# A change to a kernel

A Trainium2 kernel in raw Bass. Each change is traced through the code before it is run; then its result is given, and at the end why.

## The inputs

From the reference program:

~~~python
D_MODEL = 1024
BATCH = 1
SEQ = 256
DEPTH = 2
SSD_EXPAND = 2
SSD_INNER = SSD_EXPAND * D_MODEL
SSD_HEAD_DIM = 64
SSD_HEADS = SSD_INNER // SSD_HEAD_DIM
SSD_GROUPS = 4
SSD_STATE = 128
SSD_CONV = 5
SSD_CHUNK = 128
SSD_CONV_CH = SSD_INNER + 2 * SSD_GROUPS * SSD_STATE
DIFF_HEAD_DIM = 64
DIFF_HEADS = D_MODEL // (2 * DIFF_HEAD_DIM)
DIFF_WIDTH = DIFF_HEADS * 2 * DIFF_HEAD_DIM
Q_BLOCK = 128
ROPE_THETA = 10000.0
MEM_TOKENS = 256
CROSS_HEADS = 4
CROSS_HEAD_DIM = D_MODEL // CROSS_HEADS
CROSS_WIDTH = CROSS_HEADS * CROSS_HEAD_DIM
N_BRANCH = 3
IN_COLS = (SSD_INNER + SSD_CONV_CH + 2 * SSD_HEADS + 4 * DIFF_WIDTH
           + 2 * CROSS_WIDTH + N_BRANCH * D_MODEL)
DEEPNORM_ALPHA = (2 * DEPTH) ** 0.25
DEEPNORM_BETA = (8 * DEPTH) ** -0.25
NORM_EPS = 1e-5
N_META = 16
CONV_GROUPS = 8
CONV_GROUP_DIM = 64
D_CONV = CONV_GROUPS * CONV_GROUP_DIM
CONV_WIDTH = 3
MLA_HEADS = 8
QK_NOPE = 64
QK_ROPE = 32
V_HEAD = 64
Q_LORA = 256
KV_LORA = 128
NEG_INF = -1e30
def setup_inputs(seed=0):
    out = dict(first_inputs(seed))
    for name, value in second_inputs(seed + 1).items():
        if name != "x":
            out[name + "_2"] = value
    return out
def setup_inputs(seed=0):
    import zlib
    import numpy as np
    out = dict(_drawn_inputs(seed))
    spreads = {}
    factors = {'mem': 6.403,
     'conv_b': 8.0,
     'd_skip': 8.0,
     'ssd_norm_w': 8.0,
     'diff_lam': 8.0,
     'diff_norm_w': 8.0,
     'w_mem_kv': 6.037,
     'w_br_cross': 6.103,
     'gate_b': 8.0,
     'ln_g': 3.697,
     'ln_b': 3.611,
     'mix_b_gate_2': 8.0,
     'q_norm_g_2': 8.0,
     'kv_norm_g_2': 8.0}
    for name, (base, spread) in spreads.items():
        noise = np.random.default_rng([zlib.crc32(name.encode()), seed]).standard_normal(out[name].shape)
        drawn = base * np.exp(spread * noise) if base else spread * noise
        out[name] = __import__('jax').numpy.asarray(drawn.astype(out[name].dtype))
    for name, factor in factors.items():
        out[name] = (out[name] * factor).astype(out[name].dtype)
    return out
~~~

## The kernel

This version passes the check below. Parts that the changes do not touch are left out, as marked.

~~~python
import math
from contextlib import ExitStack
import concourse.bass as bass
from concourse import mybir
import numpy as np
F32 = mybir.dt.float32
F32R = mybir.dt.float32r
I32 = mybir.dt.int32
ACT = mybir.ActivationFunctionType
ALU = mybir.AluOpType
AXX = mybir.AxisListType.X
ds = bass.ds
P = 128
D = 1024
KT = D // P
DEPTH = 2
SEQ = 256
META = 16
TOK2 = META + SEQ
TOK_TILES = [(0, 128), (128, 128), (256, 16)]
SSD_INNER, SSD_HEADS, GROUPS, HEADS_PER_GROUP = 2048, 32, 4, 8
# ... lines 22 to 33 left out
SUB = 4
# ... lines 35 to 37 left out
D_FF = 2816
FT = D_FF // P
# ... lines 40 to 45 left out
PB_CONVB, PB_NORM, PB_GATE, PB_LNG, PB_LNB, PB_DNW = 0, 24, 40, 64, 72, 80
PB_ROWS = 81
PA_ROWS = CONV_TAPS * CONV_TILES
PC_LNG, PC_LNB, PC_GATE, PC_CONV, PC_QN, PC_KVN = 0, 24, 48, 64, 76, 78
PC_ROWS = 79
K_ID = 0
K_MU = K_ID + P
K_ML = K_MU + 2 * P
K_ONES = K_ML + 2 * P
K_MEAN = K_ONES + P
# ... lines 56 to 62 left out
K_EPS = K_INV + 1
K_SUB = K_EPS + 2
K_COLS = K_SUB + P
PARAM_LOADS = 1 + DEPTH * 18
RAW = 2
# ... lines 68 to 73 stand in the diff
A_H, B_H, C_H, D_H = 0, 32, 64, 76
BASE2_Q, BASE2_H = DEPTH * L1_Q, SETUP_H + DEPTH * L1_H
L2_Q, L2_H = 46, 92
DN_Q = 11
M1_Q, M3_Q, M4_Q, M5_Q, F2_Q = 17, 21, 25, 27, 29
M1_H, M3_H, M4_H, M5_H, F2_H = 26, 34, 54, 62, 66
# ... lines 80 to 121 left out
def build(nc, a):
    ctx = ExitStack()
    with ctx:
        def sb(name, shape, dt=F32):
            return ctx.enter_context(nc.sbuf_tensor(name, shape, dt))
# ... lines 127 to 132 left out
        w_hi = sb("w_hi", [P, PARTS, KT, P], F32R)
        w_lo = sb("w_lo", [P, PARTS, KT, P], F32R)
        const = sb("const", [P, K_COLS])
        xT = sb("xT", [P, KT, TOK2])
        x_hi = sb("x_hi", [P, KT, TOK2], F32R)
        x_lo = sb("x_lo", [P, KT, TOK2], F32R)
        mem_hi = sb("mem_hi", [P, KT, SEQ], F32R)
# ... lines 140 to 144 left out
        scratch, scratch_r = overlaid("scratch", [P, SCRATCH])
        pa_all = sb("pa_all", [P, DEPTH, PA_ROWS])
# ... lines 147 to 152 stand in the diff
        skip = sb("skip", [P, DEPTH, 16])
        cosT = sb("cosT", [P, SEQ])
        sinT = sb("sinT", [P, SEQ])
# ... lines 156 to 160 left out
        norm_bias = sb("norm_bias", [P, KT])
        stats = sb("stats", [P, 64])
        ps = [ctx.enter_context(nc.psum_tensor(f"ps{i}", [P, 512], F32)) for i in range(8)]
        def view(buf, at, n, w):
            return buf[:, at:at + n * w].rearrange("p (n w) -> p n w", w=w)
        ident = const[:, K_ID:K_ID + P]
# ... lines 167 to 178 left out
        lat_sq = view(big, 1024 + 8 * TOK2, 3, TOK2)
        y_conv = view(big, FT * TOK2, 4, TOK2)
# ... lines 181 to 186 stand in the diff
            def __call__(self, n, w):
                v = view(scratch, self.at, n, w)
# ... lines 189 to 191 left out
        cut = Cut()
# ... lines 193 to 197 left out
        cut = Cut()
        conv_in = cut(6, SEQ + 4)
# ... lines 200 to 211 left out
        cut = Cut()
# ... lines 213 to 221 left out
        cut = Cut(8192)
        part = cut(6, SEQ)
        m_sum = cut(2, SEQ)
        cut = Cut()
# ... lines 226 to 231 stand in the diff
        b_in, c_in, cu = cut(4, TOK2), cut(4, TOK2), cut(4, TOK2 + 4)
        lat_raw, lat, lat_rs = cut(3, TOK2), cut(3, TOK2), cut(3, TOK2)
# ... lines 234 to 238 left out
        out_tok = view(big, 0, 2, D)
# ... lines 240 to 242 left out
        wr = [sem(f"weights_in{i}") for i in range(RAW)]
        hi_ready = sem("weights_hi_ready")
        lo_ready = sem("weights_lo_ready")
        gd = sem("tile_done")
# ... lines 247 to 262 stand in the diff
            return w.rearrange("l (k p) c -> l p k c", p=P)
# ... lines 264 to 269 left out
        def _(sp):
# ... lines 271 to 332 left out
            def feed_forward(l, Q, up, down):
                with sp.Fori(0, FT // 2) as i:
                    for u in range(2):
                        cols(Q + i, u, l, up, u * D_FF + i * 256)
                with sp.Fori(0, 2) as i:
                    for u in range(6):
                        cols(Q + i * 3 + DN_Q, u, l, down, (u // 3) * 256 + i * 512, (u % 3) * 8, DOWN_KT[u % 3])
            with sp.Fori(0, DEPTH) as l:
# ... lines 341 to 346 left out
                with sp.Fori(0, 4) as i:
# ... lines 348 to 352 left out
                    sp.dma_start(w_ukv, wcols("w_ukv_2", l, 0, 1, i * 256, 256)).then_inc(S["mla_weights"], 16)
# ... lines 354 to 356 left out
                        unit(L + i + M4_Q, u, l, (0, 4, 0, 2 * P, "w_br_conv_2", 0, c), (4, 4, 0, 2 * P, "w_br_mla_2", 0, c))
# ... lines 358 to 377 stand in the diff
            with pool.Fori(0, DEPTH) as l:
                pool.memset(y_sum, 0.0)
                with pool.Fori(0, 4 * GROUPS // 2) as p:
                    for t in range(2):
                        pool.drain()
# ... lines 383 to 389 stand in the diff
            mm = pe.matmul
            def bank(T, k):
                pe.wait_ge(gf[k % 2], T + k // 2 + 1)
# ... lines 393 to 398 left out
            def read(T, k):
                pe.wait_ge(gf[k % 2], T + k // 2 + 2)
            def split(Q, p):
                pe.wait_ge(lo_ready, 4 * Q + p + 1 + LO_CREDIT)
            def passes(out, s, j, x, xj, first, last):
                wh, wl, xh, xl = w_hi[:, s, j, :], w_lo[:, s, j, :], x[0][:, xj, :], x[1][:, xj, :]
                mm(out, wh, xh, start=first, stop=False)
                mm(out, wh, xl, start=False, stop=False)
                return mm(out, wl, xh, start=False, stop=last)
            def proj(Q, T, k, p, x, n=SEQ, j0=0, nk=KT):
                bank(T, k)
                split(Q, p)
                for j in range(j0, j0 + nk):
                    m = passes(ps[k % 2][:, 0:n], p % PARTS, j, x, j, j == j0, j == j0 + nk - 1)
                return m.then_inc(gd, 1)
            x1 = (x_hi[:, :, META:TOK2], x_lo[:, :, META:TOK2])
# ... lines 415 to 435 stand in the diff
            def turn(srcs):
                nonlocal k
                pe.wait_ge(gf[k % 2], k // 2 + 1)
# ... lines 439 to 457 left out
            tri_le, tri_ge = mu[:, 0:P], ml[:, P:2 * P]
# ... lines 459 to 469 stand in the diff
                    for d, t, parts in ((0, 0, ((tri_le, 0),)), (0, 1, ((ones, 0), (tri_le, 1))),
                                        (1, 1, ((tri_ge, 1),)), (1, 0, ((ones, 1), (tri_ge, 0)))):
                        c = slice(d * SSD_HEADS, (d + 1) * SSD_HEADS)
# ... lines 473 to 478 left out
                    mm(rows_out[:, P:SEQ], a_tok[:, 1, fwd], tri_le, start=False, stop=True)
                    mm(rows_out[:, SEQ:2 * SEQ], a_tok[:, 1, bwd], ml, start=True, stop=False)
                    mm(rows_out[:, SEQ:SEQ + P], a_tok[:, 0, bwd], tri_ge, start=False, stop=True).then_inc(S["row_done"], 1)
# ... lines 482 to 492 stand in the diff
                        pe.wait_ge(S["cum_ready"], l + 1)
                        pe.wait_ge(S["row_ready"], l + 1)
# ... lines 495 to 635 left out
                def project_out(Q, T, NL, x, n, merged):
                    pe.wait_ge(S["merged_ready"], merged + 3)
                    for o in range(2):
                        bank(T, o)
                        split(Q, o)
                        for j in range(KT - 2):
                            passes(ps[o][:, 0:n], o, j, x, j, j == 0, False)
                    pe.wait_ge(S["merged_ready"], merged + 4)
                    for o in range(2):
# ... lines 645 to 680 stand in the diff
                for n in range(4):
                    for u in range(3):
                        for o in range(2):
                            if u == 0:
                                bank(T + FT, 2 * n + o)
                            p = 6 * n + 2 * u + o
                            split(Q + DN_Q, p)
                            if n == o == 0:
                                pe.wait_ge(S["h_ready"], f * FT + 8 * u + DOWN_KT[u])
                            for j in range(DOWN_KT[u]):
# ... lines 691 to 716 stand in the diff
                mm(ps[2][:, 0:TOK2], ones, lat_sq[:, 1, :], start=False, stop=True)
                mm(ps[3][:, 0:TOK2], ones, lat_sq[:, 2, :], start=True, stop=True).then_inc(S["lsum_done"], 1)
                read(T, 3)
# ... lines 720 to 776 left out
                with pe.Fori(0, 2) as i:
                    pe.wait_ge(S["mla_ready"], l * 4 + 5)
                    Q, T = L + i + M4_Q, LH + i * 4 + M4_H
                    for p in range(4):
                        proj(Q, T, 2 * p, p, y2, TOK2, 0, 4)
# ... lines 782 to 795 stand in the diff
                return act.activation(out, in_, f, **kw)
            def copy(out, in_, scale=1.0):
                return act.activation(out, in_, ACT.Copy, scale=scale)
            def done(T, k):
                act.wait_ge(gd, T * 2 + k + 1)
            def split(Q, p):
                if p % 2 == 0:
                    act.wait_ge(wr[p // 2 % RAW], (Q + p // PARTS + 1) * UNIT_INC)
                copy(w_hi[:, p % PARTS, :, :], raw[:, p // 2 % RAW, :, (p % 2) * P:(p % 2 + 1) * P]).then_inc(hi_ready, 1)
# ... lines 805 to 810 stand in the diff
                for h in range(2):
                    act.wait_ge(S["centred"], NL * 2 + h + 1)
                    t = slice(2 * h, 2 * h + 2)
                    fn(squares[:, t, 0:n], xT[:, t, c], ACT.Square).then_inc(S["sq_ready"], 1)
# ... lines 815 to 828 stand in the diff
            taps, pb_, pc_ = [t[:, :, :].rearrange("p l n -> p (l n)") for t in (pa_all, pb_all, pc_all)]
# ... lines 830 to 837 left out
            for f in range(KT):
                done(0, k)
                copy(mem_hi[:, f, :], ps[k % 2][:, 0:SEQ]).then_inc(S["mem_hi_ready"], 1)
                k += 1
# ... lines 842 to 847 stand in the diff
            m.then_inc(S["sel_ready"], 1)
            act.wait_ge(S["lam_dot"], 1)
            fn(stats[:, 4:8], stats[:, 0:4], ACT.Exp).then_inc(S["lam_exp"], 1)
# ... lines 851 to 864 left out
            with act.Fori(0, DEPTH) as l:
                L, LH = l * L1_Q, l * L1_H + SETUP_H
                for g in range(GROUPS):
                    Q, T, G = L + g * 4 + A_Q, LH + g * 8 + A_H, l * GROUPS + g
                    def conv_tanh(j):
# ... lines 870 to 872 left out
                        fn(xbc_t[:, j % 2, :], xbc[:, j, :], ACT.Tanh).then_inc(S["conv_tanh"], 1)
                    zeros = view(const, K_CAUS2, 6, 2)
                    copy(conv_in[:, :, 0:2], zeros)
# ... lines 876 to 882 stand in the diff
                           bias=pb_[:, ds(l * PB_ROWS + first + PB_CONVB, 1)]).then_inc(S["first_tap"], 1)
# ... lines 884 to 943 left out
                    def evac(k, out, scale=1.0):
                        done(T, k)
                        copy(out, ps[k % 2][:, 0:SEQ], scale).then_inc(gf[k % 2], 1)
# ... lines 947 to 999 left out
                for c in range(8):
# ... lines 1001 to 1003 left out
                    copy(y_hi[:, 4 * c:4 * c + 4, :], y_all[:, 4 * c:4 * c + 4, :]).then_inc(S["y_hi_ready"], 1)
                with act.Fori(0, 4) as i:
                    Q, T = L + i * 2 + C_Q, LH + i * 3 + C_H
                    for p, k in ((4, 0), (5, 1), (6, 0), (7, 1), (8, 2), (9, 3), (10, 4), (11, 5)):
# ... lines 1008 to 1022 stand in the diff
                        fn(ff_t[:, j, :], ps[j][:, 0:TOK2], ACT.Tanh, scale=0.5).then_inc(S["ff_tanh"], 1)
                        split(Q + i, j + 4)
                    for j in range(2):
# ... lines 1026 to 1032 stand in the diff
                        square(T + FT, 4, TOK2)
                        square(T + FT, 5, TOK2)
                    n, u, o = r // 6, r % 6 // 2, r % 2
                    if u < 2:
# ... lines 1037 to 1053 stand in the diff
                evac(T, 3, kr_raw[0:QD, :], m=QD)
                split(Q, 7)
# ... lines 1056 to 1103 left out
                with act.Fori(0, 2) as i:
                    Q, T = L + i + M4_Q, LH + i * 4 + M4_H
                    for j in range(2):
                        for p in (2 * j, 2 * j + 1):
# ... lines 1108 to 1126 stand in the diff
            taps, pb_, pc_ = [t[:, :, :].rearrange("p l n -> p (l n)") for t in (pa_all, pb_all, pc_all)]
            def done(T, k):
                v.wait_ge(gd, T * 2 + k + 1)
            def read(T, k):
                v.wait_ge(gf[k % 2], T + k // 2 + 2)
            hh_f, conv_f, mla_f = h_hi.bitcast(F32), y2_hi[:, 0:4, :].bitcast(F32), y2_hi[:, 4:8, :].bitcast(F32)
            xh_f, wh_f = x_hi[:, :, :].bitcast(F32), w_hi[:, :, :, :].bitcast(F32)
            def flat(x):
                return x.rearrange("p a s -> p (a s)")
            def wide(x, n):
                return x.unsqueeze(1).to_broadcast([P, n, x.shape[1]])
# ... lines 1138 to 1140 left out
            def split(Q, p):
                v.wait_ge(hi_ready, 4 * Q + p + 1)
                tt(w_lo[:, p % PARTS, :, :], raw[:, p // 2 % RAW, :, (p % 2) * P:(p % 2 + 1) * P], wh_f[:, p % PARTS, :, :],
                   ALU.subtract).then_inc(lo_ready, 1)
# ... lines 1145 to 1147 left out
            for f in range(KT):
                v.wait_ge(S["mem_hi_ready"], f + 1)
                tt(mem_lo[:, f, :], ps[f % 2][:, 0:SEQ], mem_hi[:, f, :].bitcast(F32), ALU.subtract).then_inc(gf[f % 2], 1)
            for h in range(2):
                v.wait_ge(S["x_hi_ready"], 4 * h + 4)
                x_rest(h)
# ... lines 1154 to 1159 stand in the diff
            v.tensor_reduce(stats[:, 0:2 * DEPTH], lam_tmp.rearrange("p l (a c) -> p (l a) c", a=4)[:, 0:2 * DEPTH, :], AXX,
                            ALU.add).then_inc(S["lam_dot"], 1)
            v.wait_ge(S["lam_exp"], 1)
# ... lines 1163 to 1192 left out
            def sum_tile(T, NL, o, scale, n):
                if o == 0:
                    v.wait_ge(S["x_full"], NL + 1)
                done(T, o)
                c, p = slice(TOK2 - n, TOK2), ps[o % 2][:, 0:n]
                if o < SUB:
# ... lines 1199 to 1239 stand in the diff
            with v.Fori(0, DEPTH) as l:
# ... lines 1241 to 1425 left out
                with v.Fori(0, 4) as i:
# ... lines 1427 to 1440 left out
                    v.wait_ge(S["merged_hi"], l * 4 + i + 1)
                    tt(x_lo[:, ds(i * 2, 2), META:TOK2], m_sum, xh_f[:, ds(i * 2, 2), META:TOK2], ALU.subtract).then_inc(S["merged_ready"], 1)
                for o in range(KT):
# ... lines 1444 to 1475 stand in the diff
                for k in range(5):
# ... lines 1477 to 1575 left out
                for o in range(KT):
# ... lines 1577 to 1585 stand in the diff
        "w_uq_2", "kv_norm_g_2", "w_ukv_2", "w_br_conv_2", "w_br_mla_2", "w_o_2", "ffn2_w_up_2", "ffn2_w_down_2",
        "ln_g_2", "ln_b_2"]
# ... lines 1588 to 1594 stand in the diff
        arrays[f"in_{name}"] = v
# ... lines 1596 to 1602 left out
~~~

## The check

Each version is built for the chip and then run in the instruction-level simulator with its race detector on. The run must end, and the outputs must be finite and agree with the reference within bounds. A version can fail by a data race, a semaphore race, a deadlock, NaN or inf, wrong values, a read of memory that it has not written, or a refusal by the build. The simulator fills memory that was never written with NaN and refuses most reads of bytes that still belong to an earlier tile.

## Change 1, to the kernel above

~~~diff
--- before.py
+++ after.py
@@ -68,6 +68,7 @@
 PARTS = 4
 UNIT_INC = 32
 LO_CREDIT = 3
+WARM = 30
 SETUP_H = 15
 L1_Q, L1_H = 42, 80
 A_Q, B_Q, C_Q, D_Q = 0, 16, 32, 40
@@ -147,6 +148,8 @@
         pb_all = sb("pb_all", [P, DEPTH, PB_ROWS])
         pc_all = sb("pc_all", [P, DEPTH, PC_ROWS])
         w_dt = sb("w_dt", [P, DEPTH, KT, 2 * SSD_HEADS])
+        w_dt_hi = sb("w_dt_hi", [P, DEPTH, KT, 2 * SSD_HEADS], F32R)
+        w_dt_lo = sb("w_dt_lo", [P, DEPTH, KT, 2 * SSD_HEADS], F32R)
         dt_bias = sb("dt_bias_b", [P, DEPTH, 64])
         neg_a = sb("neg_a", [P, DEPTH, 64])
         skip_all = sb("skip_all", [P, DEPTH, SSD_HEADS])
@@ -181,6 +184,7 @@
         y2_lo = view(big_r, FT * TOK2, 8, TOK2)
         gate1 = view(gates, 0, 24, SEQ)
         gate2 = view(gates, 0, 16, TOK2)
+        out_bank = (ps[0], ps[1], ps[5], ps[6])
         class Cut:
             def __init__(self, at=0):
                 self.at = at
@@ -226,6 +230,7 @@
         part2, m_sum2 = cut(4, TOK2), cut(2, TOK2)
         cut = Cut()
         squares = cut(KT, TOK2)
+        x_sum, off_sum, sq_sum = cut(2, TOK2), cut(1, TOK2)[:, 0, :], cut(2, TOK2)
         off2, rstd, rstd_in = cut(1, TOK2)[:, 0, :], cut(1, TOK2)[:, 0, :], cut(1, TOK2)[:, 0, :]
         ff_t, ff_g, ff_h = cut(2, TOK2), cut(2, TOK2), cut(2, TOK2)
         cut = Cut()
@@ -247,16 +252,16 @@
         gf = [sem(f"bank_free{i}") for i in range(2)]
         out_done = sem("out_done")
         params_in = sem("params_in")
-        names = ("x_hi_ready mem_hi_ready rope_ready x_ready dt_done dt_pre dt_exp a_ready row_done row_hi row_ready cum_ready sel_ready first_tap conv_acc "
+        names = ("dt_hi_ready dt_lo_ready x_hi_ready mem_hi_ready rope_ready x_ready dt_done dt_pre dt_exp a_ready row_done row_hi row_ready cum_ready sel_ready first_tap conv_acc "
                  "conv_tanh conv_ready xs_turned xdt_ready cb_done bc_done expo_ready decay_ready w_ready y_done "
                  "y_gated y_squared sq_added ssq_done ssd_var ssd_rs ssd_ready "
                  "rot_done qk_ready s_done s_max p_ready mix_ready mix_turned mixT_ready pv_done o_squared osum_done "
                  "o_var o_rsq att_ready dg_tanh cg_tanh cs_done cs_max cp_ready cn_ready "
                  "cturned cT_ready cpv_done cross_ready "
-                 "y_hi_ready y_split merged_sum merged_hi merged_ready mean_done centred sq_ready off_done off_squared var_done var_ready rstd_ready ln_scaled bias_ready x_full "
+                 "y_hi_ready y_split merged_sum merged_hi merged_ready mean_done centred x_summed off_summed sq_summed sq_ready off_done off_squared var_done var_ready rstd_ready ln_scaled bias_ready x_full "
                  "ff_tanh h_hi_ready h_ready down_part mla_weights conv2_made mla_hi lat_squared lsum_done lvar_ready lrs_ready lat_ready "
                  "krot_done kr_ready qrot_done q_ready s2_done s2_masked s2_max "
-                 "lam_dot lam_exp nega_exp angles_ready p2_ready p2_norm p2_turned p2T_ready pv2_done mla_ready out_ready")
+                 "lam_dot lam_exp nega_exp angles_ready p2_ready p2_norm p2_turned p2T_ready pv2_done mla_ready x_out out_turned out_copied_act out_copied_dve")
         S = {n: sem(n) for n in names.split()}
         block = ctx.enter_context(nc.Block())
         def rows(w):
@@ -358,20 +363,21 @@
                 for u in range(4):
                     cols(L + M5_Q, u, l, "w_o_2", u * 256)
                 feed_forward(l, L + F2_Q, "ffn2_w_up_2", "ffn2_w_down_2")
-            for slot in range(RAW):
-                sp.wait_ge(lo_ready, 4 * (BASE2_Q + DEPTH * L2_Q) + 2 * slot + 1)
-                sp.sem_inc(wr[slot], UNIT_INC)
-            for t in range(2):
-                for b in range(2):
-                    sp.wait_ge(gf[b], BASE2_H + DEPTH * L2_H + t + 2)
-                sp.dma_start(a["out"][0, t * P:(t + 1) * P, :], out_tok[:, t, :]).then_inc(out_done, 16)
-            sp.wait_ge(out_done, 32)
+            sp.wait_ge(S["out_copied_act"], 1)
+            sp.dma_start(a["out"][0, 0:P, 0:512], out_tok[:, 0, 0:512]).then_inc(out_done, 16)
+            sp.wait_ge(S["out_copied_dve"], 1)
+            sp.dma_start(a["out"][0, P:2 * P, 0:512], out_tok[:, 1, 0:512]).then_inc(out_done, 16)
+            sp.wait_ge(S["out_copied_act"], 2)
+            sp.dma_start(a["out"][0, 0:P, 512:D], out_tok[:, 0, 512:D]).then_inc(out_done, 16)
+            sp.wait_ge(S["out_copied_dve"], 2)
+            sp.dma_start(a["out"][0, P:2 * P, 512:D], out_tok[:, 1, 512:D]).then_inc(out_done, 16)
+            sp.wait_ge(out_done, 64)
         @block.gpsimd
         def _(pool):
             def add_bias(NL, n):
                 pool.wait_ge(S["bias_ready"], NL + 1)
+                pool.wait_ge(S["x_ready"], NL * KT + KT + KT)
                 for o in range(KT):
-                    pool.wait_ge(S["x_ready"], NL * KT + KT + o + 1)
                     x = xT[:, o, TOK2 - n:TOK2]
                     m = pool.tensor_tensor(x, x, norm_bias[:, o:o + 1].to_broadcast([P, n]), ALU.add)
                 m.then_inc(S["x_full"], 1)
@@ -383,7 +389,7 @@
                         pool.wait_ge(S["y_squared"], l * 16 + p * 2 + t + 1)
                         pool.tensor_tensor(y_sum, y_sum, y_sq[:, t, :], ALU.add).then_inc(S["sq_added"], 1)
                 add_bias(l, SEQ)
-            with pool.Fori(0, 3 * DEPTH) as n:
+            with pool.Fori(0, 3 * DEPTH - 1) as n:
                 add_bias(n + DEPTH, TOK2)
         @block.tensor
         def _(pe):
@@ -415,21 +421,51 @@
             x2 = (x_hi, x_lo)
             mem = (mem_hi, mem_lo)
             y1, y2, hidden = (y_hi, y_lo), (y2_hi, y2_lo), (h_hi, h_lo)
-            def mean_part(T, o, n):
+            def first_three(Q, T, x, ready, n):
+                for o in range(2):
+                    bank(T, o)
+                for o in range(3):
+                    split(Q, o)
+                outs = (ps[0][:, 0:n], ps[1][:, 0:n], ps[6][:, 0:n])
+                for j in range(KT):
+                    pe.wait_ge(S["x_hi_ready"], ready + j + 1)
+                    for o, out in enumerate(outs):
+                        mm(out, w_hi[:, o, j, :], x[0][:, j, :], start=(j == 0), stop=False)
+                    for o, out in enumerate(outs):
+                        mm(out, w_lo[:, o, j, :], x[0][:, j, :], start=False, stop=False)
+                    pe.wait_ge(S["x_ready"], ready + j + 1)
+                    for o, out in enumerate(outs):
+                        m = mm(out, w_hi[:, o, j, :], x[1][:, j, :], start=False, stop=(j == KT - 1))
+                        if j == KT - 1:
+                            m.then_inc(gd, 1)
+            def mean_tiles(NL, n):
+                pe.wait_ge(S["x_summed"], NL + 1)
+                mm(ps[2][:, 0:n], const[:, K_SUB:K_SUB + P], x_sum[:, 0, 0:n], start=True, stop=True).then_inc(S["mean_done"], 1)
+            def off_first(NL, n):
+                pe.wait_ge(S["off_summed"], NL + 1)
+                mm(ps[4][:, 0:n], const[:, K_MEAN:K_MEAN + P], off_sum[:, 0:n], start=True, stop=False)
+            def square_first(NL, n):
+                pe.wait_ge(S["sq_summed"], NL + 1)
+                mm(ps[3][:, 0:n], const[:, K_MEAN:K_MEAN + P], sq_sum[:, 0, 0:n], start=True, stop=False)
+            def off_part(T, o, n):
                 read(T, o)
-                m = mm(ps[2][:, 0:n], const[:, K_SUB:K_SUB + P], xT[:, o, TOK2 - n:TOK2], start=(o == 0), stop=(o == SUB - 1))
-                if o == SUB - 1:
-                    m.then_inc(S["mean_done"], 1)
+                m = mm(ps[4][:, 0:n], const[:, K_MEAN:K_MEAN + P], xT[:, o, TOK2 - n:TOK2], start=False, stop=(o == KT - 1))
+                if o == KT - 1:
+                    m.then_inc(S["off_done"], 1)
             def square_part(NL, o, n):
-                pe.wait_ge(S["sq_ready"], NL * 6 + (o // 2 + 1 if o < SUB else o - 1))
-                m = mm(ps[3][:, 0:n], const[:, K_MEAN:K_MEAN + P], squares[:, o, 0:n], start=(o == 0), stop=(o == KT - 1))
+                pe.wait_ge(S["sq_ready"], NL * 6 + o - 1)
+                m = mm(ps[3][:, 0:n], const[:, K_MEAN:K_MEAN + P], squares[:, o, 0:n], start=False, stop=(o == KT - 1))
                 if o == KT - 1:
                     m.then_inc(S["var_done"], 1)
-            def off_part(T, o, n):
-                read(T, o)
-                m = mm(ps[4][:, 0:n], const[:, K_MEAN:K_MEAN + P], xT[:, o, TOK2 - n:TOK2], start=(o == SUB), stop=(o == KT - 1))
-                if o == KT - 1:
-                    m.then_inc(S["off_done"], 1)
+            def keep_warm(count):
+                for j in range(count):
+                    mm(ps[7][:, 0:SEQ], mem_hi[:, j % KT, 0:P], mem_hi[:, j % KT, :], start=True, stop=True)
+            def last_sums(T, NL, n):
+                off_part(T, 6, n)
+                square_part(NL, 6, n)
+                off_part(T, 7, n)
+                square_part(NL, 7, n)
+                keep_warm(WARM)
             pe.wait_ge(tabs_in, 16)
             pe.wait_ge(inputs_in, 32)
             k = 0
@@ -459,11 +495,15 @@
             with pe.Fori(0, DEPTH) as l:
                 L, LH = l * L1_Q, l * L1_H + SETUP_H
                 def dt_tiles():
-                    pe.wait_ge(S["x_full"], l + 1)
+                    pe.wait_ge(S["dt_lo_ready"], 1)
                     for t in range(2):
+                        out = ps[2 + t][:, 0:64]
                         for j in range(KT):
-                            m = mm(ps[2 + t][:, 0:64], xT[:, j, META + t * P:META + (t + 1) * P],
-                                   w_dt[:, ds(l, 1), j, :].rearrange("p a c -> p (a c)"), start=(j == 0), stop=(j == KT - 1))
+                            xh, xl = [x[:, j, META + t * P:META + (t + 1) * P] for x in (x_hi, x_lo)]
+                            wh, wl = [w[:, ds(l, 1), j, :].rearrange("p a c -> p (a c)") for w in (w_dt_hi, w_dt_lo)]
+                            mm(out, xh, wh, start=(j == 0), stop=False)
+                            mm(out, xh, wl, start=False, stop=False)
+                            m = mm(out, xl, wh, start=False, stop=(j == KT - 1))
                         m.then_inc(S["dt_done"], 1)
                 def cumulate():
                     pe.wait_ge(S["a_ready"], l + 1)
@@ -482,11 +522,10 @@
                 for g in range(GROUPS):
                     Q, T, G = L + g * 4 + A_Q, LH + g * 8 + A_H, l * GROUPS + g
                     if g == 0:
-                        pe.wait_ge(S["x_ready"], l * KT + KT)
-                    for k in range(9):
+                        first_three(Q, T, x1, l * KT, SEQ)
+                        dt_tiles()
+                    for k in range(3 if g == 0 else 0, 9):
                         proj(Q, T, k, k, x1)
-                        if g == 0 and k == 1:
-                            dt_tiles()
                     if g == 0:
                         cumulate()
                     if g == 0:
@@ -645,36 +684,17 @@
                         for j in range(KT - 2, KT):
                             m = passes(ps[o][:, 0:n], o, j, x, j, False, j == KT - 1)
                         m.then_inc(gd, 1)
-                    for o in range(KT):
-                        if o >= 2:
-                            proj(Q, T, o, o, x, n)
-                        if 0 < o <= SUB:
-                            mean_part(T, o - 1, n)
-                        if o == 6:
-                            for k in range(SUB):
-                                square_part(NL, k, n)
-                            off_part(T, 4, n)
-                            off_part(T, 5, n)
-                    for k in (4, 5):
-                        square_part(NL, k, n)
-                    for k in (6, 7):
-                        off_part(T, k, n)
-                    for k in (6, 7):
-                        square_part(NL, k, n)
+                    for o in range(2, KT):
+                        proj(Q, T, o, o, x, n)
+                        if o == 4:
+                            mean_tiles(NL, n)
+                    off_first(NL, n)
+                    square_first(NL, n)
+                    last_sums(T, NL, n)
                 project_out(L + D_Q, LH + D_H, l, x1, SEQ, l * 4)
-            def first_pair(Q, T, x, ready):
-                for o in range(2):
-                    bank(T, o)
-                    split(Q, o)
-                for j in range(KT):
-                    pe.wait_ge(S["x_ready"], ready + j + 1)
-                    m = [passes(ps[o][:, 0:TOK2], o, j, x, j, j == 0, j == KT - 1) for o in range(2)]
-                for o in range(2):
-                    m[o].then_inc(gd, 1)
             def feed_forward(f, Q, T, NL):
-                first_pair(Q, T, x2, NL * KT)
-                for k in (2, 3):
-                    proj(Q, T, k, k, x2, TOK2)
+                first_three(Q, T, x2, NL * KT, TOK2)
+                proj(Q, T, 3, 3, x2, TOK2)
                 with pe.Fori(0, FT // 2 - 1) as i:
                     for k in range(4):
                         proj(Q + i + 1, T + i * 2 + 2, k, k, x2, TOK2)
@@ -691,26 +711,17 @@
                                 k = 8 * u + j
                                 m = passes(ps[o][:, 0:TOK2], p % PARTS, j, hidden, k, k == 0, k == FT - 1)
                             m.then_inc(S["down_part"] if u < 2 else gd, 1)
-                        for o in (2 * n - 2, 2 * n - 1):
-                            if u == 0 and 0 <= o < SUB:
-                                mean_part(T + FT, o, TOK2)
-                            if u == 0 and o >= SUB:
-                                off_part(T + FT, o, TOK2)
-                            if u == 1 and o >= SUB:
-                                square_part(NL, o, TOK2)
-                        if u == 0 and n == 3:
-                            for o in range(SUB):
-                                square_part(NL, o, TOK2)
-                for o in (6, 7):
-                    off_part(T + FT, o, TOK2)
-                for o in (6, 7):
-                    square_part(NL, o, TOK2)
-            with pe.Fori(0, DEPTH) as l:
+                        if n == 2 and u == 0:
+                            mean_tiles(NL, TOK2)
+                off_first(NL, TOK2)
+                square_first(NL, TOK2)
+                last_sums(T + FT, NL, TOK2)
+            for l in range(DEPTH):
                 L, LH, NL = l * L2_Q + BASE2_Q, l * L2_H + BASE2_H, l * 3 + DEPTH
                 feed_forward(l * 2, L, LH, NL)
                 Q, T = L + M1_Q, LH + M1_H
-                first_pair(Q, T, x2, NL * KT + KT)
-                for k in range(2, 6):
+                first_three(Q, T, x2, NL * KT + KT, TOK2)
+                for k in range(3, 6):
                     proj(Q, T, k, k, x2, TOK2)
                 pe.wait_ge(S["lat_squared"], l + 1)
                 mm(ps[2][:, 0:TOK2], ones, lat_sq[:, 0, :], start=True, stop=False)
@@ -782,14 +793,12 @@
                         proj(Q, T, 2 * p + 1, p, y2, TOK2, 4, 4)
                 project_out(L + M5_Q, LH + M5_H, NL + 1, x2, TOK2, l * 4 + 4 * DEPTH)
                 feed_forward(l * 2 + 1, L + F2_Q, LH + F2_H, NL + 2)
-            pe.wait_ge(S["x_full"], 4 * DEPTH + 1)
-            T = BASE2_H + DEPTH * L2_H
-            for k in range(4):
-                pe.wait_ge(gf[k % 2], T + k // 2 + 1)
-                t, h = k // 2, k % 2
-                for j in range(4):
-                    m = pe.transpose(ps[k % 2][:, j * P:(j + 1) * P], xT[:, 4 * h + j, META + t * P:META + (t + 1) * P], ident)
-                m.then_inc(gd, 1)
+            for j in range(KT):
+                pe.wait_ge(S["x_out"], j + 1)
+                for t in range(2):
+                    m = pe.transpose(out_bank[2 * (j // 4) + t][:, j % 4 * P:(j % 4 + 1) * P], xT[:, j, META + t * P:META + (t + 1) * P], ident)
+                    if j % 4 == 3:
+                        m.then_inc(S["out_turned"], 1)
         @block.scalar
         def _(act):
             def fn(out, in_, f, **kw):
@@ -805,6 +814,8 @@
             def split_after(Q, T, k, p):
                 done(T, k)
                 split(Q, p)
+            def root_table():
+                fn(stats[:, 56:57], const[:, K_ONES:K_ONES + 1], ACT.Sqrt)
             def first_squares(NL, b_col, params, n):
                 copy(norm_bias[:, :], params[:, ds(b_col, KT)]).then_inc(S["bias_ready"], 1)
                 c = slice(TOK2 - n, TOK2)
@@ -815,14 +826,15 @@
             def square(T, o, n):
                 act.wait_ge(gf[o % 2], T + o // 2 + 2)
                 fn(squares[:, o, 0:n], xT[:, o, TOK2 - n:TOK2], ACT.Square).then_inc(S["sq_ready"], 1)
-            def layer_norm(T, NL, eps, n):
+            def layer_norm(NL, eps, n, last_split, final=False):
                 c = slice(TOK2 - n, TOK2)
-                for o in (6, 7):
-                    square(T, o, n)
                 act.wait_ge(S["off_done"], NL + 1)
                 fn(off2[:, 0:n], ps[4][:, 0:n], ACT.Square).then_inc(S["off_squared"], 1)
                 act.wait_ge(S["var_ready"], NL + 1)
                 fn(rstd_in[:, 0:n], rstd[:, 0:n], ACT.Sqrt, bias=const[:, K_EPS + eps:K_EPS + eps + 1]).then_inc(S["rstd_ready"], 1)
+                if final:
+                    return
+                last_split()
                 for o in range(KT):
                     act.wait_ge(S["ln_scaled"], NL * KT + o + 1)
                     fn(x_hi[:, o, c], xT[:, o, c], ACT.Identity, bias=norm_bias[:, o:o + 1]).then_inc(S["x_hi_ready"], 1)
@@ -842,6 +854,7 @@
             for h in range(2):
                 copy(x_hi[:, 4 * h:4 * h + 4, :], xT[:, 4 * h:4 * h + 4, :]).then_inc(S["x_hi_ready"], 4)
             act.wait_ge(params_in, 16 * PARAM_LOADS)
+            copy(w_dt_hi[:, :, :, :], w_dt[:, :, :, :]).then_inc(S["dt_hi_ready"], 1)
             fn(neg_a[:, :, :], neg_a[:, :, :], ACT.Exp).then_inc(S["nega_exp"], 1)
             for r in (0, SSD_HEADS):
                 m = copy(head_sel[r:r + SSD_HEADS, :], const[r:r + SSD_HEADS, K_ID + r:K_ID + r + SSD_HEADS])
@@ -876,7 +889,8 @@
                     copy(conv_in[:, :, 2 + SEQ:4 + SEQ], zeros)
                     for j in range(6):
                         done(T, j)
-                        copy(conv_in[:, j, 2:2 + SEQ], ps[j % 2][:, 0:SEQ]).then_inc(gf[j % 2], 1)
+                        bank = ps[6] if g == 0 and j == 2 else ps[j % 2]
+                        copy(conv_in[:, j, 2:2 + SEQ], bank[:, 0:SEQ]).then_inc(gf[j % 2], 1)
                         act.drain()
                         first = g * 4 + j if j < 4 else g + 16 + 4 * (j - 4)
                         fn(xbc[:, j, :], conv_in[:, j, 0:SEQ], ACT.Identity, scale=taps[:, ds(l * PA_ROWS + first, 1)],
@@ -1008,15 +1022,17 @@
                         split_after(Q, T, k, p)
                     act.wait_ge(S["merged_sum"], l * 4 + i + 1)
                     copy(x_hi[:, ds(i * 2, 2), META:TOK2], m_sum).then_inc(S["merged_hi"], 1)
-                for o in range(KT):
+                for o in range(KT - 1):
                     split_after(L + D_Q, LH + D_H, o, o + 4)
-                    if o == 5:
+                    if o == 4:
                         first_squares(l, l * PB_ROWS + PB_LNB, pb_, SEQ)
-                    if o == 6:
-                        square(LH + D_H, 4, SEQ)
-                        square(LH + D_H, 5, SEQ)
-                layer_norm(LH + D_H, l, 0, SEQ)
-            def feed_forward(f, Q, T, NL, b_col):
+                    if o >= 5:
+                        square(LH + D_H, o - 1, SEQ)
+                root_table()
+                for o in (6, 7):
+                    square(LH + D_H, o, SEQ)
+                layer_norm(l, 0, SEQ, lambda: split(L + D_Q, KT + 3))
+            def feed_forward(f, Q, T, NL, b_col, final=False):
                 with act.Fori(0, FT // 2) as i:
                     for j in range(2):
                         done(T + i * 2, j)
@@ -1026,7 +1042,7 @@
                         split_after(Q + i, T + i * 2, 2 + j, j + 6)
                         act.wait_ge(gf[j], T + i * 2 + 3)
                         copy(h_hi[:, ds(i * 2 + j, 1), :].rearrange("p a s -> p (a s)"), ff_h[:, j, :]).then_inc(S["h_hi_ready"], 1)
-                for r in range(4 * 6):
+                for r in range(4 * 6 - 1):
                     if r == 14:
                         first_squares(NL, b_col, pc_, TOK2)
                     if r == 18:
@@ -1037,17 +1053,21 @@
                         act.wait_ge(S["down_part"], f * 16 + (4 * n + 2 * u + o + 1))
                     else:
                         done(T + FT + n, o)
-                    split(Q + DN_Q, r + 4)
-                layer_norm(T + FT, NL, 1, TOK2)
-            with act.Fori(0, DEPTH) as l:
+                    if not final or r < 20:
+                        split(Q + DN_Q, r + 4)
+                root_table()
+                for o in (6, 7):
+                    square(T + FT, o, TOK2)
+                layer_norm(NL, 1, TOK2, lambda: split(Q + DN_Q, 4 * 6 + 3), final)
+            for l in range(DEPTH):
                 L, LH, NL, row = l * L2_Q + BASE2_Q, l * L2_H + BASE2_H, l * 3 + DEPTH, l * PC_ROWS
                 feed_forward(l * 2, L, LH, NL, row + PC_LNB)
                 Q, T = L + M1_Q, LH + M1_H
-                def evac(T, k, out, scale=1.0, m=P):
+                def evac(T, k, out, scale=1.0, m=P, bank=None):
                     done(T, k)
-                    copy(out, ps[k % 2][0:m, 0:TOK2], scale).then_inc(gf[k % 2], 1)
+                    copy(out, (bank or ps[k % 2])[0:m, 0:TOK2], scale).then_inc(gf[k % 2], 1)
                 for k in range(3):
-                    evac(T, k, lat_raw[:, k, :])
+                    evac(T, k, lat_raw[:, k, :], bank=ps[6] if k == 2 else None)
                     split(Q, k + 4)
                 act.drain()
                 fn(lat_sq, lat_raw, ACT.Square).then_inc(S["lat_squared"], 1)
@@ -1108,19 +1128,25 @@
                             split_after(Q, T, 2 * p + 1, p + 4)
                         act.wait_ge(S["merged_sum"], l * 4 + i * 2 + (4 * DEPTH + j + 1))
                         copy(x_hi[:, ds(i * 4 + 2 * j, 2), :], m_sum2).then_inc(S["merged_hi"], 1)
-                for o in range(KT):
+                for o in range(KT - 1):
                     split_after(L + M5_Q, LH + M5_H, o, o + 4)
-                    if o == 5:
+                    if o == 4:
                         first_squares(NL + 1, row + (PC_LNB + KT), pc_, TOK2)
-                    if o == 6:
-                        square(LH + M5_H, 4, TOK2)
-                        square(LH + M5_H, 5, TOK2)
-                layer_norm(LH + M5_H, NL + 1, 0, TOK2)
-                feed_forward(l * 2 + 1, L + F2_Q, LH + F2_H, NL + 2, row + (PC_LNB + 2 * KT))
-            T = BASE2_H + DEPTH * L2_H
-            for k in range(4):
-                done(T, k)
-                copy(out_tok[:, k // 2, (k % 2) * 512:(k % 2) * 512 + 512], ps[k % 2][:, :]).then_inc(gf[k % 2], 1)
+                    if o >= 5:
+                        square(LH + M5_H, o - 1, TOK2)
+                root_table()
+                for o in (6, 7):
+                    square(LH + M5_H, o, TOK2)
+                layer_norm(NL + 1, 0, TOK2, lambda: split(L + M5_Q, KT + 3))
+                feed_forward(l * 2 + 1, L + F2_Q, LH + F2_H, NL + 2, row + (PC_LNB + 2 * KT), l == DEPTH - 1)
+            def out_copy(k):
+                act.wait_ge(S["out_turned"], k + 1)
+                copy(out_tok[:, k % 2, (k // 2) * 512:(k // 2 + 1) * 512], out_bank[k][:, :]).then_inc(S["out_copied_act"], 1)
+            for o in range(KT):
+                act.wait_ge(S["ln_scaled"], (4 * DEPTH - 1) * KT + o + 1)
+                fn(xT[:, o, META:TOK2], xT[:, o, META:TOK2], ACT.Identity, bias=norm_bias[:, o:o + 1]).then_inc(S["x_out"], 1)
+            out_copy(0)
+            out_copy(2)
         @block.vector
         def _(v):
             tt, ts, stt = v.tensor_tensor, v.tensor_scalar, v.scalar_tensor_tensor
@@ -1154,6 +1180,8 @@
             v.sem_inc(S["x_full"], 1)
             v.wait_ge(params_in, 16 * PARAM_LOADS)
             v.wait_ge(tabs_in, 16)
+            v.wait_ge(S["dt_hi_ready"], 1)
+            tt(w_dt_lo[:, :, :, :], w_dt[:, :, :, :], w_dt_hi[:, :, :, :].bitcast(F32), ALU.subtract).then_inc(S["dt_lo_ready"], 1)
             li = lam_in.rearrange("p l (a b c) -> p (l a) b c", a=2, b=2)
             tt(lam_tmp.rearrange("p l (a c) -> p (l a) c", a=4)[:, 0:2 * DEPTH, :], li[:, :, 0, :], li[:, :, 1, :], ALU.mult)
             v.drain()
@@ -1199,41 +1227,80 @@
                     stt(xT[:, o, c], xT[:, o, c], scale, p, ALU.mult, ALU.add).then_inc(gf[o % 2], 1)
                 else:
                     tt(xT[:, o, c], xT[:, o, c], p, ALU.add).then_inc(gf[o % 2], 1)
+            def sum_first(NL, n):
+                c = slice(TOK2 - n, TOK2)
+                v.drain()
+                tt(x_sum[:, :, 0:n], xT[:, 0:2, c], xT[:, 2:4, c], ALU.add)
+                v.drain()
+                tt(x_sum[:, 0, 0:n], x_sum[:, 0, 0:n], x_sum[:, 1, 0:n], ALU.add).then_inc(S["x_summed"], 1)
             def centre(NL, scale, n):
                 c = slice(TOK2 - n, TOK2)
                 v.wait_ge(S["mean_done"], NL + 1)
+                t = xT[:, SUB:KT, c]
+                stt(t, t, scale, wide(ps[2][:, 0:n], KT - SUB), ALU.mult, ALU.subtract)
                 for h in range(2):
                     t = xT[:, 2 * h:2 * h + 2, c]
                     tt(t, t, wide(ps[2][:, 0:n], 2), ALU.subtract).then_inc(S["centred"], 1)
-                t = xT[:, SUB:KT, c]
-                stt(t, t, scale, wide(ps[2][:, 0:n], KT - SUB), ALU.mult, ALU.subtract)
                 v.drain()
-            def layer_norm(NL, g_col, b_col, params, n):
+            def sum_squares(NL, n):
+                c = slice(TOK2 - n, TOK2)
+                tt(off_sum[:, 0:n], xT[:, 4, c], xT[:, 5, c], ALU.add).then_inc(S["off_summed"], 1)
+                v.wait_ge(S["sq_ready"], NL * 6 + 2)
+                tt(sq_sum[:, :, 0:n], squares[:, 0:2, 0:n], squares[:, 2:4, 0:n], ALU.add)
+                v.drain()
+                v.wait_ge(S["sq_ready"], NL * 6 + 4)
+                tt(sq_sum[:, :, 0:n], sq_sum[:, :, 0:n], squares[:, 4:6, 0:n], ALU.add)
+                v.drain()
+                tt(sq_sum[:, 0, 0:n], sq_sum[:, 0, 0:n], sq_sum[:, 1, 0:n], ALU.add).then_inc(S["sq_summed"], 1)
+            def layer_norm(NL, g_col, b_col, params, n, last_split, final=False):
                 c = slice(TOK2 - n, TOK2)
                 def less_offset(o):
                     t = xT[:, o:o + 2, c]
                     tt(t, t, wide(ps[4][:, 0:n], 2), ALU.subtract)
+                def scaled(o):
+                    stt(xT[:, o, c], xT[:, o, c], params[:, ds(g_col + o, 1)], rstd[:, 0:n], ALU.mult,
+                        ALU.mult).then_inc(S["ln_scaled"], 1)
+                def lower(o):
+                    v.wait_ge(S["x_hi_ready"], NL * KT + KT + o + 1)
+                    stt(x_lo[:, o, c], xT[:, o, c], params[:, ds(b_col + o, 1)], xh_f[:, o, c], ALU.add,
+                        ALU.subtract).then_inc(S["x_ready"], 1)
+                v.wait_ge(S["off_done"], NL + 1)
+                less_offset(0)
                 v.wait_ge(S["off_squared"], NL + 1)
-                less_offset(0)
                 v.wait_ge(S["var_done"], NL + 1)
                 tt(rstd[:, 0:n], ps[3][:, 0:n], off2[:, 0:n], ALU.subtract).then_inc(S["var_ready"], 1)
                 less_offset(2)
                 v.wait_ge(S["rstd_ready"], NL + 1)
                 v.reciprocal(rstd[:, 0:n], rstd_in[:, 0:n])
+                v.drain()
+                if final:
+                    for o in range(4):
+                        scaled(o)
+                    less_offset(4)
+                    less_offset(6)
+                    v.drain()
+                    for o in range(4, KT):
+                        scaled(o)
+                    return
+                scaled(0)
+                scaled(1)
                 less_offset(4)
+                lower(0)
+                scaled(2)
+                lower(1)
+                scaled(3)
+                lower(2)
                 less_offset(6)
-                v.drain()
-                def lower(o):
-                    v.wait_ge(S["x_hi_ready"], NL * KT + KT + o + 1)
-                    stt(x_lo[:, o, c], xT[:, o, c], params[:, ds(b_col + o, 1)], xh_f[:, o, c], ALU.add,
-                        ALU.subtract).then_inc(S["x_ready"], 1)
-                for o in range(KT):
-                    stt(xT[:, o, c], xT[:, o, c], params[:, ds(g_col + o, 1)], rstd[:, 0:n], ALU.mult,
-                        ALU.mult).then_inc(S["ln_scaled"], 1)
-                    if o >= 2:
-                        lower(o - 2)
-                lower(KT - 2)
-                lower(KT - 1)
+                scaled(4)
+                lower(3)
+                scaled(5)
+                lower(4)
+                scaled(6)
+                lower(5)
+                scaled(7)
+                lower(6)
+                lower(7)
+                last_split()
             v.wait_ge(S["rope_ready"], 1)
             for p in range(PARTS):
                 split(0, p)
@@ -1444,32 +1511,45 @@
                     if o == SUB:
                         centre(l, 2 * ALPHA, SEQ)
                     sum_tile(LH + D_H, l, o, 2 * ALPHA, SEQ)
-                    split(L + D_Q, o + 4)
-                layer_norm(l, l * PB_ROWS + PB_LNG, l * PB_ROWS + PB_LNB, pb_, SEQ)
-            def feed_forward(f, Q, T, NL, g_col, b_col):
-                with v.Fori(0, FT // 2) as i:
+                    if o == SUB - 1:
+                        sum_first(l, SEQ)
+                    if o == 6:
+                        sum_squares(l, SEQ)
+                    if o < KT - 1:
+                        split(L + D_Q, o + 4)
+                layer_norm(l, l * PB_ROWS + PB_LNG, l * PB_ROWS + PB_LNB, pb_, SEQ, lambda: split(L + D_Q, KT + 3))
+            def feed_forward(f, Q, T, NL, g_col, b_col, final=False):
+                def gated(i, third):
                     for j in range(2):
                         v.drain()
                         v.wait_ge(S["ff_tanh"], f * FT + i * 2 + j + 1)
                         stt(ff_g[:, j, :], ff_t[:, j, :], 1.0, ps[j][:, 0:TOK2], ALU.add, ALU.mult).then_inc(gf[j], 1)
                         split(Q + i, j + 4)
                     v.drain()
-                    for j in range(2):
+                    for j, up in enumerate((third, ps[1])):
                         done(T + i * 2, 2 + j)
-                        tt(ff_h[:, j, :], ff_g[:, j, :], ps[j][:, 0:TOK2], ALU.mult).then_inc(gf[j], 1)
+                        tt(ff_h[:, j, :], ff_g[:, j, :], up[:, 0:TOK2], ALU.mult).then_inc(gf[j], 1)
                         split(Q + i, j + 6)
                         v.wait_ge(S["h_hi_ready"], f * FT + i * 2 + j + 1)
                         tt(flat(h_lo[:, ds(i * 2 + j, 1), :]), ff_h[:, j, :], flat(hh_f[:, ds(i * 2 + j, 1), :]),
                            ALU.subtract).then_inc(S["h_ready"], 1)
+                gated(0, ps[6])
+                with v.Fori(1, FT // 2) as i:
+                    gated(i, ps[0])
                 for n in range(4):
                     for r in range(6):
                         if n == 2 and r == 2:
                             centre(NL, 4 * ALPHA, TOK2)
+                        if n == 3 and r == 2:
+                            sum_squares(NL, TOK2)
                         if r >= 4:
                             sum_tile(T + FT, NL, 2 * n + r - 4, 4 * ALPHA, TOK2)
-                        split(Q + DN_Q, 6 * n + r + 4)
-                layer_norm(NL, g_col, b_col, pc_, TOK2)
-            with v.Fori(0, DEPTH) as l:
+                        if n == 1 and r == 5:
+                            sum_first(NL, TOK2)
+                        if 6 * n + r < (20 if final else 4 * 6 - 1):
+                            split(Q + DN_Q, 6 * n + r + 4)
+                layer_norm(NL, g_col, b_col, pc_, TOK2, lambda: split(Q + DN_Q, 4 * 6 + 3), final)
+            for l in range(DEPTH):
                 L, LH, NL, row = l * L2_Q + BASE2_Q, l * L2_H + BASE2_H, l * 3 + DEPTH, l * PC_ROWS
                 feed_forward(l * 2, L, LH, NL, row + PC_LNG, row + PC_LNB)
                 Q, T = L + M1_Q, LH + M1_H
@@ -1577,9 +1657,17 @@
                     if o == SUB:
                         centre(NL + 1, 2 * ALPHA, TOK2)
                     sum_tile(LH + M5_H, NL + 1, o, 2 * ALPHA, TOK2)
-                    split(L + M5_Q, o + 4)
-                layer_norm(NL + 1, row + (PC_LNG + KT), row + (PC_LNB + KT), pc_, TOK2)
-                feed_forward(l * 2 + 1, L + F2_Q, LH + F2_H, NL + 2, row + (PC_LNG + 2 * KT), row + (PC_LNB + 2 * KT))
+                    if o == SUB - 1:
+                        sum_first(NL + 1, TOK2)
+                    if o == 6:
+                        sum_squares(NL + 1, TOK2)
+                    if o < KT - 1:
+                        split(L + M5_Q, o + 4)
+                layer_norm(NL + 1, row + (PC_LNG + KT), row + (PC_LNB + KT), pc_, TOK2, lambda: split(L + M5_Q, KT + 3))
+                feed_forward(l * 2 + 1, L + F2_Q, LH + F2_H, NL + 2, row + (PC_LNG + 2 * KT), row + (PC_LNB + 2 * KT), l == DEPTH - 1)
+            for k in (1, 3):
+                v.wait_ge(S["out_turned"], k + 1)
+                v.tensor_copy(out_tok[:, k % 2, (k // 2) * 512:(k // 2 + 1) * 512], out_bank[k][:, :]).then_inc(S["out_copied_dve"], 1)
 _INS = ["x", "mem", "positions", "w_in", "conv_w", "conv_b", "dt_bias", "a_log", "d_skip", "ssd_norm_w", "diff_lam",
         "diff_norm_w", "w_mem_kv", "w_br_ssd", "w_br_diff", "w_br_cross", "gate_b", "w_out", "ln_g", "ln_b",
         "meta_tokens_2", "ffn1_w_up_2", "ffn1_w_down_2", "mix_w_in_2", "mix_b_gate_2", "conv_w_2", "q_norm_g_2",
@@ -1588,7 +1676,7 @@
 def kernel(**inputs):
     import concourse.bacc as bacc
     from concourse.bass_utils import run_bass_kernel_spmd
-    nc = bacc.Bacc("TRN2", target_bir_lowering=False, num_devices=1)
+    nc = bacc.Bacc("TRN2", target_bir_lowering=False, num_devices=1, dynamic_dma_scratch_size=2048)
     arrays, args = {}, {}
     for name in _INS:
         v = np.ascontiguousarray(inputs[name])
~~~

### Trace

1. The hunks, in order.
- Constant `WARM = 30`.
- SBUF `w_dt_hi`, `w_dt_lo`, 4096 bytes per partition each. The DMA scratch argument becomes 2048.
- `out_bank` = ps0, ps1, ps5, ps6.
- Scratch gains `x_sum`, `off_sum`, `sq_sum`.
- New semaphores for dt, partial sums and output. SP's tail has four half-row stores and loses its `wr` increments.
- Pool waits once for all `x_ready` and handles one norm fewer.
- PE: `first_three` (third output in ps6), pre-summed norm matmuls, `keep_warm` on ps7, dt in three passes, transposes after `x_out`.
- Act: delayed last split, `root_table`, squares moved, final bias in place.
- Vector: `sum_first`, `sum_squares`, reordered `centre` and `layer_norm`, final form.
- On PE, Act and Vector the second network's outer loops become Python loops.

2. Scratch extent. `squares` is 8*272 = 2176 words and the new sums take 5*272 = 1360, to 3536. `off2`, `rstd`, `rstd_in` reach 4352 and the six `ff_*` tiles reach 5984. `part` and `m_sum` already run from 8192 to 10240, so this fits. `lat_raw` starts at 1088+1088+1104 = 3280 and overlaps `sq_sum` and `rstd`. Act fills it after `done(T, k)`, and PE reaches that only past `pe.wait_ge(S["x_ready"], ready + j + 1)`, after the last `scaled`. No overlap in time. SBUF grows by 8192 bytes while the scratch argument shrinks. The full total cannot be formed, since `raw`, `big` and others are left out.

3. Are the tail's weight counts still met? The last feed-forward starts at unit 29 of 46, and its down part at 40, with six units: splits 0 to 23. Act and Vector both stop at `r < 20`, that is p = 23. PE's last p is 6*3+2*2+1 = 23. The removed `sp.sem_inc(wr[slot], UNIT_INC)` served only splits 24 to 27, which are gone too. This balances.

4. `first_three` counts. `bank(T,0)` and `bank(T,1)` guard ps0 and ps1; three `gd` increments give `done(T,0..2)`. Act frees k=2 from ps6 into `gf[0]`, or Vector does in `gated(0, ps[6])`. `bank(T,3)` needs k=1, and `bank(T,4)` needs k=0 and k=2. For l=0, `x_hi_ready` needs 1..8 and setup gives 4+4. For NL=2 it needs 17..24 and norm 1 ends at 24. The middle k=3 and last k=8 have the same parity as before.

5. dt operands: Act writes `w_dt_hi` after all parameters, and Vector writes `w_dt_lo` after `dt_hi_ready`. PE waits `dt_lo_ready`. Activations `x_hi` and `x_lo` were awaited by `first_three` with the bias already in them, so the lost `x_full` wait is replaced.

6. Can `project_out` deadlock? Vector does tile 3, then `x_summed`. PE does o=4, needing only tiles 0 and 2, then the mean. Vector centres. Act, after `done(T,4)` and split 8, waits `centred`. At o=5 Act squares tile 4 and at o=6 tile 5, so `sq_ready` reaches NL*6+4. Vector waits for it at o=6 before split 10. Act needs raw slot 1 reloaded, which needs Vector's split 7, done at o=3. PE's tile 7 needs tile 5 and split 7. No cycle. Moving the `norm_bias` copy to o=4 is covered: `done(T,4)` implies tile 2, which followed `x_full`.

7. Can the feed-forward down part deadlock? `x_summed` comes at index 11 and PE's mean follows p=13. Vector centres at index 14, and Act squares tiles 4 and 5 at index 18. Vector needs four squares at index 20. Every wait points backwards. The delayed split 27 reuses slot 3 after `square(T + FT, 7, ...)`, which implies tile 7 was consumed.

8. Vector reading its own writes. In `layer_norm`, `less_offset(4)` precedes `scaled(2)`, whose increment Act awaits before the `x_hi_ready` that `lower(2)` needs. `scaled(4)` comes after that, so it is ordered. `lower(4)` covers `less_offset(6)` before `scaled(6)` in the same manner.

In `sum_squares`, `off_sum` reads `xT[:, 5]`. In `project_out` tile 5 is followed by split 9, then `done(T,6)`, tile 6 and the read. `done(T,6)` leads back to `bank(T,6)`, which is `gf[0]` and tile 4, not tile 5. There is no drain. The Trainium skill's VectorE page says that the pipeline drain is no visibility fence, though one intervening operation removed the measured staleness. So this is a formal unordered read-after-write with two operations between. In the feed-forward, Act's `square(T + FT, 5, TOK2)` precedes split 22, which Vector awaits, and that case closes.

9. PSUM readers in the norm. Act runs:
`act.wait_ge(S["off_done"], NL + 1)` then `fn(off2[:, 0:n], ps[4][:, 0:n], ACT.Square)`.
Vector formerly waited `off_squared` before its first read of ps4. Now it runs:
`v.wait_ge(S["off_done"], NL + 1)` then `less_offset(0)`, which reads `wide(ps[4][:, 0:n], 2)`, and only then `v.wait_ge(S["off_squared"], NL + 1)`.
Does anything else separate the two reads? Before the wait Act has finished square 7 and Vector has finished tile 7. Both become ready on the one `off_done` increment, and neither waits for the other. With n=256 Act reads 256 columns and Vector 512 elements, on all 128 partitions of bank 4. The Trainium skill's PSUM page states that ScalarE-read against VectorE-read on one bank and quadrant raises the collision error and returns wrong data. The pair is unordered in all eight norms, first at l=0.

10. Remaining places. The ps2 read in `centre` has no Act reader. `keep_warm` overwrites ps7 with start=True from initialised `mem_hi`; earlier ps7 users are in left-out lines. The output order is `x_out`, eight transposes per half, `out_turned` 1..4. Act copies banks 0 and 2, Vector banks 1 and 3, all distinct. ps0 and ps1 were released through `read(T,6)` and `read(T,7)`. SP's waits on 1, 1, 2, 2 match the copies, and 4*16 = 64. Final bias: pool stops at NL=6 and Act adds it after `ln_scaled` 57..64.

11. Weighing. Counts, splits and lifetimes hold on the printed lines. Two unordered pairs remain: the simultaneous ps4 reads by Act and Vector, which follow one increment on every schedule, and the weaker same-engine read of tile 5 in `project_out`. Both are of the data-race kind. The ps4 pair is met in the first layer norm if the detector counts two reads as a bank conflict; if it does not, little else stands against a pass. The forecast is a bank conflict on ps4, with substantial doubt.

Verdict before the run: it fails with a data race (chance of passing: 47 in 100).

### Result

The version failed with a data race.

~~~text
RaceCondition: Single-core race (core 0)
READ(xT) without proper synchronization with prior op WRITE(xT) which is DVE instruction #694, but this READ is only synchronized with DVE instructions through #692.
Prior Instruction I-17359 : DVE TensorTensor wait:S[tile_done]>=R[DVE_tmp_17356] out=[dt.float32@xT_set+1376:[[2176, 128], [1, 256]]] in=[dt.float32@xT_set+1376:[[2176, 128], [1, 256]], dt.float32@ps1_set:[[512, 128], [1, 256]]] op=AluOpType.add  update:S[bank_free1]++1
Current Instruction I-17368 : DVE TensorTensor out=[dt.float32@scratch_set+2720:[[10368, 128], [1, 256]]] in=[dt.float32@xT_set+1104:[[2176, 128], [1, 256]], dt.float32@xT_set+1376:[[2176, 128], [1, 256]]] op=AluOpType.add  update:S[off_summed]++1
~~~

## Trying a fix

Step 8 found it: in `project_out`, tile 5's add into `xT` is DVE #694 (I-17359). The `off_sum` add (I-17368) reads that tile while covered only through #692. A `v.drain()` heading `sum_squares` supplies the order for all its callers.

~~~diff
--- before.py
+++ after.py
@@ -1245,4 +1245,5 @@
             def sum_squares(NL, n):
                 c = slice(TOK2 - n, TOK2)
+                v.drain()
                 tt(off_sum[:, 0:n], xT[:, 4, c], xT[:, 5, c], ALU.add).then_inc(S["off_summed"], 1)
                 v.wait_ge(S["sq_ready"], NL * 6 + 2)
~~~

The drain completes tiles 4 to 6 before the `off_sum` read, just as the drain in `sum_first` does for tiles 0 to 3. It moves no count, takes no space and waits on no other engine. Later reads in `layer_norm` are covered by drains or by the Act round trip. What remains is a fault that the first one hid: the paired `ps4` reads, or a reuse of `ps6`, `ps7` or `stats` in left-out lines. Chance of passing: 72 in 100.

The patched version failed with a data race.

~~~text
PsumBankConflict: PSUM bank conflict (core 0): Activation READ(ps4) and the earlier DVE READ(ps4) both use PSUM bank 4, partitions 0-31, and nothing orders them: the earlier instruction is DVE instruction #703 and engine Activation is only synchronized with DVE instructions through #702. Two engines may not access one 2048-byte PSUM bank within the same 32-partition quadrant at the same time, reads included and whether or not their bytes overlap (here partitions 0-127 on DVE and 0-127 on Activation): the bank is one single-ported RAM per partition and the hardware does not arbitrate. On trn2 the NEFF runs to completion and NRT reports TRAINIUM_NC_ERROR_TYPE_PSUM_COLLISION (NRT_EXEC_COMPLETED_WITH_ERR, code 1004), a colliding read can return corrupted data and a colliding Activation or DVE write is mostly dropped; measured for every pairing of a PE write, an Activation read or write and a DVE read or write in one block, clean across quadrants and across banks. Order the two with a semaphore wait, or put them on different banks. (neuron-cc's scheduler fences such pairs, in a pass conco
~~~

### A second try, on top of the first

The first try's cause was right: the `xT` race is gone and a second fault that it hid now shows, the one in step 9. The message, cut at its end, pairs an Activation read of `ps4` with the earlier DVE read #703, while Activation is ordered only through DVE #702. In `layer_norm` Act waits for `off_done` and squares `ps4` into `off2`. Vector waits for the same count, and the change put `less_offset(0)`, which reads `ps4`, ahead of its `off_squared` wait. One increment of PE therefore frees both readers on all 128 partitions of one bank. A repair has to order the two reads or put them on different banks. Moving the call behind the `off_squared` wait does so in every norm, the final form included, without a new semaphore. The new `off_done` wait can stay.

~~~diff
--- before.py
+++ after.py
@@ -1267,6 +1267,6 @@
                         ALU.subtract).then_inc(S["x_ready"], 1)
                 v.wait_ge(S["off_done"], NL + 1)
+                v.wait_ge(S["off_squared"], NL + 1)
                 less_offset(0)
-                v.wait_ge(S["off_squared"], NL + 1)
                 v.wait_ge(S["var_done"], NL + 1)
                 tt(rstd[:, 0:n], ps[3][:, 0:n], off2[:, 0:n], ALU.subtract).then_inc(S["var_ready"], 1)
~~~

Act raises `off_squared` when its only read of `ps4` ends, so all four `less_offset` reads follow it. Act needs only `off_done` before that, so no cycle arises and no count changes. The output copies use distinct banks, and Act does not read `ps2` or `ps3` in the norms. Left-out readers of `ps6` and `ps7` remain the main risk, since `first_three` and `keep_warm` write there without a wait of their own. Chance of passing: 73 in 100.

The patched version passed the check.

The run confirms both orders together for the check; the patched version was not run on a chip. The patch cures both faults and keeps the new sums. It gives up the overlap of `less_offset(0)` with Act's square. The first try's "completes tiles 4 to 6" holds in `project_out` only: in the feed-forward `sum_squares` runs before tile 6's add, so the drain covers tiles 4 and 5 there. It is also more than tile 5 needs there, since Act's square already orders it. The kept `off_done` wait is now redundant. The forecasts' fears about `ps6`, `ps7` and `stats` guessed at left-out lines.

## Why change 1 failed

The rule that decides the first fault, shown by its message, is that queue order on Vector is not completion. In the passing kernel PE alone read these tiles for the offset, after `read(T, o)` had waited on `gf`; the Vector sum is new. Split 9 gives no order either: it waits on Act's split 9, which comes before Act squares tile 5, and the first `sq_ready` wait stands after the read.

The second fault has its rule in the checker's text and on the Trainium skill's PSUM page: two engines must be ordered on one bank and quadrant, even when both only read. Before the change Vector's `off_squared` wait stood before its first read of that bank.

On a chip, harm from the first fault is unclear. The skill's VectorE page says that a same-engine read-after-write needs protection, but that one intervening operation removed the measured staleness. Here two intervene. Not run on a chip.

The trace in hindsight. The forecast was right, but it rested first on the ps4 pair; the fault reported first was found in step 8 and ranked second.

Step 11 is false in "little else stands against a pass": the tile 5 read of step 8 has neither a sufficient wait nor a drain, and it stopped the run before the first layer norm's reads of ps4.

Step 9 holds, and the doubt of step 11 about it is settled: the checker does count two reads as a bank conflict, and it reported the pair once the first fault was cured.

Step 10 left ps7's earlier users, and step 2 the SBUF total, on left-out lines. The failing run got past the build, and the pass of the patched version settles both for the check.

To carry over. When a sum moves from PE to Vector, the `gf` wait that ordered it after Vector's own writes is lost. Check each operand of the new Vector read for a drain, or for a wait that leads back to the completion of that tile's write or of a later Vector compute instruction; a wait that leads back only to an earlier one is not enough. When a wait moves below a PSUM read, check which other engine's access to that bank it kept apart, reads included.
